# Stick-breaking attention: order of the tensor-engine work within a unit (carry, in-block sums and weighted-value products)

A Trainium2 kernel in raw Bass, reviewed for correctness before it was run.

## The reference

~~~python
import math
import jax, jax.numpy as jnp
from jax import lax
import numpy as np
D_MODEL = 1024
BATCH = 1
SEQ = 1024
DEPTH = 1
HEAD_DIM = 64
DIL_GROUPS = ((128, 1), (512, 4), (2048, 16))
N_DIL_GROUPS = 3
A_HEADS_PER_GROUP = 4
A_HEADS = N_DIL_GROUPS * A_HEADS_PER_GROUP
A_WIDTH = A_HEADS * HEAD_DIM
A_OUT = A_HEADS_PER_GROUP * HEAD_DIM
SB_HEADS = 8
SB_WIDTH = SB_HEADS * HEAD_DIM
BLOCK = 128
ROPE_THETA = 10000.0
MEM_LEN = 256
X_HEADS = 4
X_HEAD_DIM = 128
X_WIDTH = X_HEADS * X_HEAD_DIM
D_FF = ((8 * D_MODEL // 3 + 127) // 128) * 128
CONV_WIDTH = 3
EPS = 1e-6
IN_COLS = 3 * A_WIDTH + 3 * SB_WIDTH + 2 * D_MODEL
def rms_norm(x, g):
    xf = x.astype(jnp.float32)
    y = xf * lax.rsqrt(jnp.mean(xf * xf, axis=-1, keepdims=True) + EPS)
    return (y * g.astype(jnp.float32)).astype(x.dtype)
def rope(x, pos):
    dh = x.shape[-1]
    half = dh // 2
    inv_freq = 1.0 / (ROPE_THETA ** (jnp.arange(half, dtype=jnp.float32) * (2.0 / dh)))
    ang = pos.astype(jnp.float32)[:, None] * inv_freq[None, :]
    cos = jnp.cos(ang)[None, :, None, :]
    sin = jnp.sin(ang)[None, :, None, :]
    xf = x.astype(jnp.float32)
    x1, x2 = xf[..., :half], xf[..., half:]
    out = jnp.concatenate([x1 * cos - x2 * sin, x2 * cos + x1 * sin], axis=-1)
    return out.astype(x.dtype)
def local_window_attn(q, k, v, n_back):
    n, L, dh = q.shape
    nb = -(-L // BLOCK)
    lp = nb * BLOCK
    pad = lp - L
    qp = jnp.pad(q.astype(jnp.float32), ((0, 0), (0, pad), (0, 0)))
    kp = jnp.pad(k.astype(jnp.float32), ((0, 0), (BLOCK, pad), (0, 0)))
    vp = jnp.pad(v.astype(jnp.float32), ((0, 0), (BLOCK, pad), (0, 0)))
    qb = qp.reshape(n, nb, BLOCK, dh)
    kb = jnp.concatenate([kp[:, :lp].reshape(n, nb, BLOCK, dh),
                          kp[:, BLOCK:].reshape(n, nb, BLOCK, dh)], axis=2)
    vb = jnp.concatenate([vp[:, :lp].reshape(n, nb, BLOCK, dh),
                          vp[:, BLOCK:].reshape(n, nb, BLOCK, dh)], axis=2)
    s = jnp.einsum('nbqd,nbkd->nbqk', qb, kb) * (dh ** -0.5)
    a_idx = jnp.arange(BLOCK)[:, None]
    c_idx = jnp.arange(2 * BLOCK)[None, :]
    dist = a_idx - c_idx + BLOCK
    kpos = jnp.arange(nb)[:, None, None] * BLOCK + c_idx[None] - BLOCK
    mask = ((dist >= 0) & (dist <= n_back))[None] & (kpos >= 0)
    s = jnp.where(mask[None], s, -jnp.inf)
    lse = jax.nn.logsumexp(s, axis=-1)
    p = jnp.exp(s - lse[..., None])
    o = jnp.einsum('nbqk,nbkd->nbqd', p, vb)
    return o.reshape(n, lp, dh)[:, :L], lse.reshape(n, lp)[:, :L]
def dilated_group(q, k, v, dilation, n_back):
    b, s, h, dh = q.shape
    L = s // dilation
    def split(t):
        return t.reshape(b, L, dilation, h, dh).transpose(0, 3, 2, 1, 4).reshape(b * h * dilation, L, dh)
    o, lse = local_window_attn(split(q), split(k), split(v), n_back)
    o = o.reshape(b, h, dilation, L, dh).transpose(0, 3, 2, 1, 4).reshape(b, s, h, dh)
    lse = lse.reshape(b, h, dilation, L).transpose(0, 3, 2, 1).reshape(b, s, h)
    return o, lse
def dilated_mixture(q, k, v):
    b, s = q.shape[0], q.shape[1]
    outs, lses = [], []
    for g, (window, dilation) in enumerate(DIL_GROUPS):
        sl = slice(g * A_HEADS_PER_GROUP, (g + 1) * A_HEADS_PER_GROUP)
        o, l = dilated_group(q[:, :, sl], k[:, :, sl], v[:, :, sl], dilation, window // dilation)
        outs.append(o)
        lses.append(l)
    o = jnp.stack(outs, axis=0)
    wts = jax.nn.softmax(jnp.stack(lses, axis=0), axis=0)
    y = jnp.sum(wts[..., None] * o, axis=0)
    return y.reshape(b, s, A_OUT)
def stick_breaking(q, k, v):
    b, s, h, dh = q.shape
    nb = s // BLOCK
    qf = q.astype(jnp.float32) * (dh ** -0.5)
    kf = k.astype(jnp.float32)
    vf = v.astype(jnp.float32)
    qb = qf.reshape(b, nb, BLOCK, h, dh).transpose(1, 0, 3, 2, 4)
    kpos = jnp.arange(s)
    def block(args):
        qblk, t0 = args
        z = jnp.einsum('bhqd,bshd->bhqs', qblk, kf)
        tq = t0 + jnp.arange(BLOCK)
        mask = kpos[None, :] < tq[:, None]
        log_keep = jnp.where(mask, jax.nn.log_sigmoid(-z), 0.0)
        after = lax.cumsum(log_keep, axis=3, reverse=True) - log_keep
        a = jnp.where(mask, jnp.exp(jax.nn.log_sigmoid(z) + after), 0.0)
        return jnp.einsum('bhqs,bshd->bhqd', a, vf)
    o = lax.map(block, (qb, jnp.arange(nb) * BLOCK))
    return o.transpose(1, 0, 3, 2, 4).reshape(b, s, h * dh)
def memory_cross_attn(n, m, w_xq, w_xkv, w_xo):
    b, s, _ = n.shape
    ml = m.shape[1]
    q = (n @ w_xq).reshape(b, s, X_HEADS, X_HEAD_DIM)
    kv = m @ w_xkv
    k = kv[..., :X_WIDTH].reshape(b, ml, X_HEADS, X_HEAD_DIM)
    v = kv[..., X_WIDTH:].reshape(b, ml, X_HEADS, X_HEAD_DIM)
    sc = jnp.einsum('bshd,bmhd->bhsm', q.astype(jnp.float32), k.astype(jnp.float32)) * (X_HEAD_DIM ** -0.5)
    p = jax.nn.softmax(sc, axis=-1)
    o = jnp.einsum('bhsm,bmhd->bshd', p, v.astype(jnp.float32)).reshape(b, s, X_WIDTH)
    return o.astype(n.dtype) @ w_xo
def conv_gated_mlp(n, w_up, conv_w, conv_b, w_down):
    u = n @ w_up
    c = u.shape[-1]
    u = lax.conv_general_dilated(
        u, conv_w.astype(u.dtype)[:, None, :], window_strides=(1,),
        padding=[(CONV_WIDTH - 1, 0)], dimension_numbers=('NWC', 'WIO', 'NWC'),
        feature_group_count=c) + conv_b.astype(u.dtype)
    gate, val = u[..., :D_FF], u[..., D_FF:]
    return (jax.nn.silu(gate) * val) @ w_down
def first_inputs(seed: int = 0) -> dict:
    key = jax.random.key(seed)
    ks = jax.random.split(key, 20)
    f32 = jnp.float32
    def w(k, shape, fan_in):
        return jax.random.normal(k, shape, f32) * (fan_in ** -0.5)
    def gain(k, shape):
        return 1.0 + 0.02 * jax.random.normal(k, shape, f32)
    L = DEPTH
    return {
        "x": jax.random.normal(ks[0], (BATCH, SEQ, D_MODEL), f32),
        "mem": jax.random.normal(ks[1], (BATCH, MEM_LEN, D_MODEL), f32),
        "ln_mix_g": gain(ks[2], (L, D_MODEL)),
        "w_in": w(ks[3], (L, D_MODEL, IN_COLS), D_MODEL),
        "b_gate": 0.02 * jax.random.normal(ks[4], (L, 2 * D_MODEL), f32),
        "w_branch_a": w(ks[5], (L, A_OUT, D_MODEL), A_OUT),
        "w_branch_b": w(ks[6], (L, SB_WIDTH, D_MODEL), SB_WIDTH),
        "w_out": w(ks[7], (L, D_MODEL, D_MODEL), D_MODEL),
        "ln_x_g": gain(ks[8], (L, D_MODEL)),
        "ln_mem_g": gain(ks[9], (L, D_MODEL)),
        "w_xq": w(ks[10], (L, D_MODEL, X_WIDTH), D_MODEL),
        "w_xkv": w(ks[11], (L, D_MODEL, 2 * X_WIDTH), D_MODEL),
        "w_xo": w(ks[12], (L, X_WIDTH, D_MODEL), X_WIDTH),
        "ln_ffn_g": gain(ks[13], (L, D_MODEL)),
        "w_up": w(ks[14], (L, D_MODEL, 2 * D_FF), D_MODEL),
        "conv_w": w(ks[15], (L, CONV_WIDTH, 2 * D_FF), CONV_WIDTH),
        "conv_b": 0.02 * jax.random.normal(ks[16], (L, 2 * D_FF), f32),
        "w_down": w(ks[17], (L, D_FF, D_MODEL), D_FF),
        "ln_f_g": gain(ks[18], (D_MODEL,)),
    }
def first_block(x, mem, ln_mix_g, w_in, b_gate, w_branch_a, w_branch_b, w_out,
              ln_x_g, ln_mem_g, w_xq, w_xkv, w_xo,
              ln_ffn_g, w_up, conv_w, conv_b, w_down, ln_f_g):
    b, s, _ = x.shape
    pos = jnp.arange(s)
    splits = [A_WIDTH, 2 * A_WIDTH, 3 * A_WIDTH,
              3 * A_WIDTH + SB_WIDTH, 3 * A_WIDTH + 2 * SB_WIDTH, 3 * A_WIDTH + 3 * SB_WIDTH,
              3 * A_WIDTH + 3 * SB_WIDTH + D_MODEL]
    h = x
    for l in range(DEPTH):
        n = rms_norm(h, ln_mix_g[l])
        proj = n @ w_in[l]
        qa, ka, va, qb, kb, vb, ga, gb = jnp.split(proj, splits, axis=-1)
        qa = rope(qa.reshape(b, s, A_HEADS, HEAD_DIM), pos)
        ka = rope(ka.reshape(b, s, A_HEADS, HEAD_DIM), pos)
        va = va.reshape(b, s, A_HEADS, HEAD_DIM)
        ya = dilated_mixture(qa, ka, va).astype(h.dtype) @ w_branch_a[l]
        yb = stick_breaking(qb.reshape(b, s, SB_HEADS, HEAD_DIM),
                            kb.reshape(b, s, SB_HEADS, HEAD_DIM),
                            vb.reshape(b, s, SB_HEADS, HEAD_DIM)).astype(h.dtype) @ w_branch_b[l]
        gate_a = jax.nn.sigmoid(ga + b_gate[l, :D_MODEL])
        gate_b = jax.nn.sigmoid(gb + b_gate[l, D_MODEL:])
        h = h + (gate_a * ya + gate_b * yb) @ w_out[l]
        n = rms_norm(h, ln_x_g[l])
        m = rms_norm(mem, ln_mem_g[l])
        h = h + memory_cross_attn(n, m, w_xq[l], w_xkv[l], w_xo[l])
        n = rms_norm(h, ln_ffn_g[l])
        h = h + conv_gated_mlp(n, w_up[l], conv_w[l], conv_b[l], w_down[l])
    return rms_norm(h, ln_f_g)
CHUNK = 64
N_META = 16
Q_BLOCK = 128
NEG_INF = -1e30
ROPE_BASE = 10000.0
FOX_HEADS = 8
FOX_HEAD_DIM = D_MODEL // (2 * FOX_HEADS)
FOX_WIDTH = FOX_HEADS * FOX_HEAD_DIM
MLA_HEADS = 8
MLA_NOPE_DIM = 64
MLA_ROPE_DIM = 32
MLA_V_DIM = D_MODEL // (2 * MLA_HEADS)
MLA_Q_RANK = D_MODEL // 4
MLA_KV_RANK = D_MODEL // 8
MLA_QK_DIM = MLA_NOPE_DIM + MLA_ROPE_DIM
MLA_WIDTH = MLA_HEADS * MLA_V_DIM
D_MIX = FOX_WIDTH + MLA_WIDTH
IN_SPLITS = (FOX_WIDTH, FOX_WIDTH, FOX_WIDTH, FOX_HEADS, FOX_WIDTH,
             MLA_Q_RANK, MLA_KV_RANK, MLA_ROPE_DIM, MLA_WIDTH)
D_IN = sum(IN_SPLITS)
def _rmsnorm(x, g):
    xf = x.astype(jnp.float32)
    r = lax.rsqrt(jnp.mean(xf * xf, axis=-1, keepdims=True) + EPS)
    return (xf * r * g.astype(jnp.float32)).astype(x.dtype)
def _rope(x, cos, sin):
    half = x.shape[-1] // 2
    x1, x2 = x[..., :half], x[..., half:]
    c, s = cos[None, :, None, :], sin[None, :, None, :]
    return jnp.concatenate([x1 * c - x2 * s, x1 * s + x2 * c], axis=-1)
def _chunk_id(p):
    return jnp.where(p < N_META, 0, 1 + (p - N_META) // CHUNK)
def _chunk_end(p):
    if p < N_META:
        return N_META
    return N_META + ((p - N_META) // CHUNK + 1) * CHUNK
def _block_sweep(q, k, v, scale, key_end, mask_and_bias):
    L = q.shape[1]
    outs = []
    for q0 in range(0, L, Q_BLOCK):
        kend = key_end(q0)
        s = jnp.einsum('bqhd,bkhd->bhqk', q[:, q0:q0 + Q_BLOCK], k[:, :kend]).astype(jnp.float32) * scale
        s = mask_and_bias(s, q0, kend)
        p = jax.nn.softmax(s, axis=-1).astype(v.dtype)
        outs.append(jnp.einsum('bhqk,bkhd->bqhd', p, v[:, :kend]))
    return jnp.concatenate(outs, axis=1)
def _layer(x, norm_pre, norm_post, w_in, b_f, q_norm, w_uq, kv_norm, w_ukv, w_out, cos, sin):
    B, L, _ = x.shape
    h = _rmsnorm(x, norm_pre)
    proj = h @ w_in
    (fq, fk, fv, f_logit, f_gate, c_q, c_kv, k_r, m_gate) = jnp.split(
        proj, np.cumsum(IN_SPLITS)[:-1].tolist(), axis=-1)
    fq = fq.reshape(B, L, FOX_HEADS, FOX_HEAD_DIM)
    fk = fk.reshape(B, L, FOX_HEADS, FOX_HEAD_DIM)
    fv = fv.reshape(B, L, FOX_HEADS, FOX_HEAD_DIM)
    log_f = jax.nn.log_sigmoid((f_logit + b_f).astype(jnp.float32))
    cum = jnp.cumsum(log_f, axis=1).transpose(0, 2, 1)
    def fox_mask_bias(s, q0, kend):
        qpos = q0 + jnp.arange(Q_BLOCK)
        kpos = jnp.arange(kend)
        decay = cum[:, :, q0:q0 + Q_BLOCK, None] - cum[:, :, None, :kend]
        return jnp.where(kpos[None, :] <= qpos[:, None], s + decay, NEG_INF)
    fox = _block_sweep(fq, fk, fv, FOX_HEAD_DIM ** -0.5,
                       lambda q0: q0 + Q_BLOCK, fox_mask_bias)
    fox = fox.reshape(B, L, FOX_WIDTH) * jax.nn.silu(f_gate)
    q = (_rmsnorm(c_q, q_norm) @ w_uq).reshape(B, L, MLA_HEADS, MLA_QK_DIM)
    q = jnp.concatenate([q[..., :MLA_NOPE_DIM], _rope(q[..., MLA_NOPE_DIM:], cos, sin)], axis=-1)
    kv = (_rmsnorm(c_kv, kv_norm) @ w_ukv).reshape(B, L, MLA_HEADS, MLA_NOPE_DIM + MLA_V_DIM)
    k_nope, mv = kv[..., :MLA_NOPE_DIM], kv[..., MLA_NOPE_DIM:]
    k_rope = _rope(k_r[:, :, None, :], cos, sin)
    k = jnp.concatenate([k_nope, jnp.broadcast_to(k_rope, (B, L, MLA_HEADS, MLA_ROPE_DIM))], axis=-1)
    def mla_mask(s, q0, kend):
        cq = _chunk_id(q0 + jnp.arange(Q_BLOCK))
        ck = _chunk_id(jnp.arange(kend))
        return jnp.where(ck[None, :] <= cq[:, None], s, NEG_INF)
    mla = _block_sweep(q, k, mv, MLA_QK_DIM ** -0.5,
                       lambda q0: min(L, _chunk_end(q0 + Q_BLOCK - 1)), mla_mask)
    mla = mla.reshape(B, L, MLA_WIDTH) * jax.nn.silu(m_gate)
    y = jnp.concatenate([fox, mla], axis=-1) @ w_out
    return x + _rmsnorm(y, norm_post)
def second_inputs(seed: int = 0) -> dict:
    key = jax.random.key(seed)
    ks = jax.random.split(key, 14)
    n = jax.random.normal
    f32 = jnp.float32
    return {
        "x": n(ks[0], (BATCH, SEQ, D_MODEL), f32),
        "meta": n(ks[1], (N_META, D_MODEL), f32),
        "norm_pre": 1.0 + 0.05 * n(ks[2], (DEPTH, D_MODEL), f32),
        "norm_post": 1.0 + 0.05 * n(ks[3], (DEPTH, D_MODEL), f32),
        "w_in": n(ks[4], (DEPTH, D_MODEL, D_IN), f32) * D_MODEL ** -0.5,
        "b_f": 2.0 + 0.5 * n(ks[5], (DEPTH, FOX_HEADS), f32),
        "q_norm": 1.0 + 0.05 * n(ks[6], (DEPTH, MLA_Q_RANK), f32),
        "w_uq": n(ks[7], (DEPTH, MLA_Q_RANK, MLA_HEADS * MLA_QK_DIM), f32) * MLA_Q_RANK ** -0.5,
        "kv_norm": 1.0 + 0.05 * n(ks[8], (DEPTH, MLA_KV_RANK), f32),
        "w_ukv": n(ks[9], (DEPTH, MLA_KV_RANK, MLA_HEADS * (MLA_NOPE_DIM + MLA_V_DIM)), f32) * MLA_KV_RANK ** -0.5,
        "w_out": n(ks[10], (DEPTH, D_MIX, D_MODEL), f32) * D_MIX ** -0.5,
    }
def second_block(x, meta, norm_pre, norm_post, w_in, b_f, q_norm, w_uq, kv_norm, w_ukv, w_out):
    B, S, D = x.shape
    L = S + N_META
    Lp = ((L + Q_BLOCK - 1) // Q_BLOCK) * Q_BLOCK
    h = jnp.concatenate([
        jnp.broadcast_to(meta.astype(x.dtype)[None], (B, N_META, D)),
        x,
        jnp.zeros((B, Lp - L, D), x.dtype)], axis=1)
    pos = jnp.arange(Lp, dtype=jnp.float32)
    inv_freq = ROPE_BASE ** (-jnp.arange(0, MLA_ROPE_DIM, 2, dtype=jnp.float32) / MLA_ROPE_DIM)
    ang = pos[:, None] * inv_freq[None, :]
    cos, sin = jnp.cos(ang).astype(x.dtype), jnp.sin(ang).astype(x.dtype)
    for l in range(DEPTH):
        h = _layer(h, norm_pre[l], norm_post[l], w_in[l], b_f[l], q_norm[l], w_uq[l],
                   kv_norm[l], w_ukv[l], w_out[l], cos, sin)
    return h[:, N_META:N_META + S]
def setup_inputs(seed=0):
    out = dict(first_inputs(seed))
    for name, value in second_inputs(seed + 1).items():
        if name != "x":
            out[name + "_2"] = value
    return out
def reference(
    x, mem, ln_mix_g, w_in, b_gate, w_branch_a, w_branch_b, w_out, ln_x_g, ln_mem_g, w_xq,
    w_xkv, w_xo, ln_ffn_g, w_up, conv_w, conv_b, w_down, ln_f_g, meta_2, norm_pre_2,
    norm_post_2, w_in_2, b_f_2, q_norm_2, w_uq_2, kv_norm_2, w_ukv_2, w_out_2,
):
    x = first_block(
        x, mem, ln_mix_g, w_in, b_gate, w_branch_a, w_branch_b, w_out, ln_x_g, ln_mem_g, w_xq,
        w_xkv, w_xo, ln_ffn_g, w_up, conv_w, conv_b, w_down, ln_f_g,
    )
    return second_block(
        x, meta_2, norm_pre_2, norm_post_2, w_in_2, b_f_2, q_norm_2, w_uq_2, kv_norm_2, w_ukv_2,
        w_out_2,
    )
_drawn_inputs = setup_inputs
def setup_inputs(seed=0):
    import zlib
    import numpy as np
    out = dict(_drawn_inputs(seed))
    spreads = {}
    factors = {'ln_mix_g': 3.94,
     'b_gate': 8.0,
     'ln_x_g': 8.0,
     'ln_mem_g': 8.0,
     'q_norm_2': 6.078,
     'kv_norm_2': 3.896,
     'ln_ffn_g': 5.76,
     'conv_b': 6.079}
    for name, (base, spread) in spreads.items():
        noise = np.random.default_rng([zlib.crc32(name.encode()), seed]).standard_normal(out[name].shape)
        drawn = base * np.exp(spread * noise) if base else spread * noise
        out[name] = __import__('jax').numpy.asarray(drawn.astype(out[name].dtype))
    for name, factor in factors.items():
        out[name] = (out[name] * factor).astype(out[name].dtype)
    return out
~~~

## The kernel before

This version passed the check below.

Parts that the change does not touch are left out, as marked.

~~~python
from contextlib import ExitStack
import concourse.bass as bass
from concourse import mybir
F32 = mybir.dt.float32
F32R = mybir.dt.float32r
BF16 = mybir.dt.bfloat16
ACT = mybir.ActivationFunctionType
ALU = mybir.AluOpType
AX_X = mybir.AxisListType.X
P = 128
D = 1024
C = D // P
T = 1024
NT = T // P
HALF = 512
MEM = 256
META = 16
HD = 64
A_GROUPS = 3
A_DIL = (1, 4, 16)
A_WIDTH = 768
SB_WIDTH = 512
X_WIDTH = 512
D_FF = 2816
FOX_WIDTH = 512
KV_CHUNKS = 4
EPS = 1e-6
NEG = -1e30
MW = 192
QA, KA, VA = 0, A_WIDTH, 2 * A_WIDTH
QB, KB, VB = 3 * A_WIDTH, 3 * A_WIDTH + SB_WIDTH, 3 * A_WIDTH + 2 * SB_WIDTH
GA = 3 * A_WIDTH + 3 * SB_WIDTH
GB = GA + D
FQ, FK, FV, FLOG, FGATE = 0, 512, 1024, 1536, 1544
CQ, CKV, KR, MGATE = 2056, 2312, 2440, 2472
# ... lines 36 to 74 left out
SB_PAIRS, SB_UNITS = 4, 24
SB_HIGH = {6: (0, 0, 0), 7: (0, 0, 1), 9: (0, 1, 0), 10: (0, 1, 1), 12: (1, 0, None), 16: (1, 1, None),
           19: (2, 0, None), 22: (2, 1, None)}
SB_LOW = {7: (0, 0), 10: (0, 1), 12: (1, 0), 16: (1, 1)}
SB_SPLIT = {9: ("high", 5), 10: ("low", 5), 16: ("high", 6), 17: ("low", 6), 22: ("high", 7), 23: ("low", 7)}
SB_OUT = (2, 3, 6, 5)
# ... lines 81 to 85 left out
NUP = 2 * D_FF // P
V_BGATE = 7 * C
V_CONVW = V_BGATE + 2 * C
V_CONVB = V_CONVW + 3 * 2 * D_FF // P
V_QN = V_CONVB + 2 * D_FF // P
V_KVN = V_QN + 2
V_BF = V_KVN + 1
V_END = V_BF + 1
# ... lines 94 to 122 left out
A_LAST = (3, 3, 1)
def key_cuts():
    cuts = []
    for t in range(NT):
        end = META + (t + 1) * P
        parts = -(-end // HALF)
        step = -(-end // (4 * parts)) * 4
        cuts.append([(k, min(step, end - k)) for k in range(0, end, step)])
    return cuts
KEY_CUTS = key_cuts()
TWO = ((0, 0, META + P), (1, META + P, META + 2 * P))
def pair_order(metas=True):
# ... lines 135 to 143 left out
    def second(h, x, riders):
# ... lines 145 to 150 left out
        if n >= 2:
            out.append(("lo", n - 2))
        if n >= LAG + 1:
            out.append(("pv",) + (lambda m: (m // 14,) + blocks[m % 14] + (m,))(n - LAG - 1))
# ... lines 155 to 166 left out
    for x in range(14):
        second(1, x, [])
    out.append(("lo", 27))
    for m in range(28 - LAG, 28):
        out.append(("pv", 1) + blocks[m % 14] + (m,))
    assert unit == (FOX_UNITS if metas else MLA_UNITS)
    return out
LAG = 3
MLA_UNITS, FOX_UNITS = 56, 59
THIRD = 348
QN, QP, KN, KVM, VN = range(5)
ROWS = 126
# ... lines 179 to 187 left out
X_UNITS = 16
def program(nc, a, out):
# ... lines 190 to 193 left out
    A_JOBS = list("wwwwwwwwwx") + ["o"] * 6
    A_UNITS = 10 + 10 + 2 + 20
# ... lines 196 to 202 left out
    X_JOBS = list("wwoo") + list("xxxw") * 2
# ... lines 204 to 222 left out
    NTILES = last.w0 + last.iters * last.tiles
    scratch_c = nc.dram_tensor("decay_rows", (2, 8, T + META), F32, kind="Internal").ap()
    scratch_t = nc.dram_tensor("residual_by_token", (T, D), F32, kind="Internal").ap()
    scratch_kv = nc.dram_tensor("memory_keys_values", (2, P, T), F32, kind="Internal").ap()
    scratch_h = nc.dram_tensor("residual_spill", (P, C * T), F32, kind="Internal").ap()
    with ExitStack() as ctx:
        def sem(name):
            return ctx.enter_context(nc.semaphore(name))
        def sb(name, shape, dt=F32, where=ctx):
            return where.enter_context(nc.sbuf_tensor(name, shape, dt))
        h_at = -(-nc.sbuf_base // 32) * 32
        hT = sb("hT", [P, C, T])
        NH = sb("NH", [P, C, T + META], F32R)
        nl_at = -(-nc.sbuf_base // 32) * 32
        NL = sb("NL", [P, C, T + META], F32R)
        w_raw = [sb(f"w_raw{s}", [P, 1024]) for s in range(2)]
        WH = [sb(f"w_high{s}", [P, 1024], F32R) for s in range(2)]
        WL = [sb(f"w_low{s}", [P, 1024], F32R) for s in range(2)]
# ... lines 241 to 262 left out
        sums_w = sb("sums_w", [P, 2, P], F32, first)
        neg_tri, neg_ones = sums_w[:, 0, :], sums_w[:, 1, :]
        xk_at = -(-nc.sbuf_base // 32) * 32
        xkT = sb("xkT", [P, KV_CHUNKS, MEM], F32, first)
        xv_at = -(-nc.sbuf_base // 32) * 32
        xv = sb("xv", [P, 2, X_WIDTH], F32, first)
        with ExitStack() as s:
# ... lines 270 to 273 left out
            MH = sb("mem_high", [P, C, MEM], F32R, s)
            ML = sb("mem_low", [P, C, MEM], F32R, s)
# ... lines 276 to 293 left out
        with ExitStack() as s:
# ... lines 295 to 297 left out
            vS = [sb(f"vS{x}", [P, NT, P], F32, s) for x in range(2)]
            triR = sb("neg_tri_r", [P, P], F32R, s)
            xS = [sb(f"xS{n}", [P, HALF], F32, s) for n in range(4)]
            spH = [sb(f"sb_soft_high{n}", [P, HALF], F32R, s) for n in range(3)]
            spL = [sb(f"sb_soft_low{n}", [P, HALF], F32R, s) for n in range(3)]
            aS = [sb(f"aS{n}", [P, HALF], F32, s) for n in range(3)]
            accS = [sb(f"accS{n}", [P, HALF], F32, s) for n in range(4)]
        with ExitStack() as s:
            YH = sb("y_high", [P, 6, T], F32R, s)
            YL = sb("y_low", [P, 6, T], F32R, s)
# ... lines 308 to 328 left out
        with ExitStack() as s:
# ... lines 330 to 348 left out
            with ExitStack() as s2:
                p32 = sb("probs", [P, 2, HALF], F32, s2)
                VH = sb("v_high", [P, NT + 1, MW], F32R, s2)
                VL = sb("v_low", [P, NT + 1, MW], F32R, s2)
                with ExitStack() as s3:
                    KS = [sb(f"key_parts{h}", [P, T + META], F32R, s3) for h in range(2)]
                    KX = [sb(f"key_rows{h}", [P, T + META], F32R, s3) for h in range(2)]
# ... lines 356 to 375 left out
        PH = [over_h(f"probs_high{n}", [P, HALF]) for n in range(4)]
        PL = [over_h(f"probs_low{n}", [P, HALF]) for n in range(4)]
        q_at = over[0]
        QS = [over_h(f"query_high{h}", [P, T]) for h in range(2)]
        QX = [over_h(f"query_rows{h}", [P, T]) for h in range(2)]
# ... lines 381 to 386 left out
        QH, QL = ([[chunk(t_, 4 * s_ + h, T) for h in range(2)] for s_ in range(2)] for t_ in (NH, NL))
        KH, KL = ([[chunk(t_, 4 * s_ + 2 + h, T + META) for h in range(2)] for s_ in range(2)] for t_ in (NH, NL))
        x_in = [nc.alloc_sbuf_tensor_at(f"x_in{n}", [P, D], F32, offset=nl_at + n * D * 4) for n in range(NT)]
        rows_of = rows_in[0:2] + x_in + rows_in[2:3]
        ps = ctx.enter_context(nc.psum_tensor("ps", [P, 8, HALF], F32))
# ... lines 392 to 455 left out
        rope_in = sem("rope_tables_landed")
        s_abs, s_e, s_l, s_sp, s_tri, s_acc, s_pv = (
            sem(x) for x in ("sb_minus_abs", "sb_exp", "sb_log", "sb_softplus_ready", "sb_sums_done",
                             "sb_carry_ready", "sb_weights_used"))
        s_of = [sem(f"sb_out_taken{x}") for x in range(2)]
        kv_moved = sem("memory_keys_values_moved")
        s_hi, s_lo, s_high, s_set = (
            sem(x) for x in ("sb_soft_high_ready", "sb_soft_low_ready", "sb_query_key_high_ready", "sb_constants_set"))
        def wait_done(eng, st, i, k):
            w, v = st.done(i, k)
            eng.wait_ge(tile_done if w else job_done, v)
        def wait_tile(eng, st, w):
            eng.wait_ge(tile_done, st.tile(0, w) + 1)
# ... lines 469 to 486 left out
        NORMS = {
# ... lines 488 to 501 left out
        UPDATED = {"x": (st_g1, 0, 0), "ffn": (st_x[1], 0, 4), "fin": (st_f1, 0, 0)}
        SUMMED = {"x": ((0, 1, 2), (3, 4)), "ffn": (tuple(range(6)),)}
        ADDS = {name: [c for g in groups for c in g[1:]] for name, groups in SUMMED.items()}
        ADDED = {"x": 0, "ffn": len(ADDS["x"])}
        NORM = {}
        BY_TOKEN = {"mem": square_sums[:, 0:2], "mix": square_sums[:, 2:2 + NT]}
        n_calls = n_chunks = n_split = n_squares = 0
        for name, norm in NORMS.items():
            NORM[name] = (n_calls, n_chunks, n_split, n_squares)
            n_squares += 0 if name in BY_TOKEN else norm[1].shape[1]
            n_calls, n_chunks = n_calls + 1, n_chunks + norm[1].shape[1]
            if not isinstance(norm[5], str):
                n_split += norm[1].shape[1]
        norm_sum = bank[0]
# ... lines 516 to 566 left out
        def std_by_token(act, name):
            sums, call = BY_TOKEN[name], NORM[name][0]
            act.wait_ge(n_ss, 2 if name == "mem" else 2 + NT)
            if call:
                act.wait_ge(n_rs, call)
            nc.scalar.activation(std[:, 0:sums.shape[1]], sums, ACT.Sqrt, scale=1.0 / D, bias=eps[:, :]).then_inc(n_std, 1)
        def norm_sums(pe, name, c):
            st, src, width, _, d, dst, sq_, nrm_ = NORMS[name]
# ... lines 575 to 586 left out
            for t in range(nt):
                mm = nc.tensor.matmul(norm_sum[0:rows, 2 * t:2 * t + 2], src_[:, t * rows:(t + 1) * rows],
                                      gain_sq[:, c, :] if name == "fin" else ones[:, 0:2],
                                      start=(c == n - 1 and t == 0), stop=(c == cs - 1), skip_group_check=True)
                if t >= nt - n:
                    mm.then_inc(sq_used, 1)
        def norm_pe(pe, name, first=0):
            st, src, width, _, d, dst, sq_, nrm_ = NORMS[name]
            call, base, split, squares = NORM[name]
            cs, nt, rows = src.shape[1], max(width // P, 1), min(width, P)
            if name not in BY_TOKEN:
                for c in range(first, cs):
                    norm_sums(pe, name, c)
# ... lines 600 to 614 left out
        def norm_dve(dve, name):
# ... lines 616 to 633 left out
            R = norm_row[:, 0:width]
# ... lines 635 to 665 left out
        def dense(pe, st, i, k, w, xh, xl, kc=C, width=T, ready=None, at=0, step=P, meta=None, parts=None,
                  last_half=None, between={}):
            slot = (st.w0 + w) % 2
            pe.wait_ge(w_ready, st.tile(i, w) + 1)
            wait_pair(pe, st, i, k)
            part = lambda t, c: t[slot][:, at + c * step:at + c * step + P]
            if meta is not None:
                if ready is not None:
                    pe.wait_ge(n_lo, NORM["prem"][2] + C)
                o = meta[0][:, meta[1]:meta[1] + META]
# ... lines 676 to 680 left out
            for h0 in range(0, width, HALF):
                n = min(HALF, width - h0)
                if last_half is not None and h0:
                    pe.wait_ge(*last_half)
                for c in range(kc):
                    if (h0, c) in between:
                        between[h0, c]()
                    if ready is not None and h0 == 0:
                        pe.wait_ge(parts or n_lo, ready + c + 1)
                    mm = three(pair[st.slot(k)][:, h0:h0 + n], part(WH, c), part(WL, c),
                               xh[:, c, h0:h0 + n], xl[:, c, h0:h0 + n], c == 0, c == kc - 1)
            return mm.then_inc(tile_done if st.jobs[k] == "w" else job_done, 1)
        def dense_meta(pe, st, k, w, u):
            slot = (st.w0 + w) % 2
            pe.wait_ge(w_ready, st.tile(0, w) + 1)
            wait_bank(pe, st, 0, u)
            for x in (2, 0, 1):
                lo, hi = x * THIRD, min((x + 1) * THIRD, T + META)
                if x == 0:
                    wait_pair(pe, st, 0, k)
                o = bank[st.bank(u)][:, 0:hi - lo] if x == 2 else pair[st.slot(k)][:, x * HALF:x * HALF + THIRD]
                for c in range(C):
                    cs = slice(c * P, (c + 1) * P)
                    mm = three(o, WH[slot][:, cs], WL[slot][:, cs], NH[:, c, lo:hi], NL[:, c, lo:hi], c == 0, c == C - 1)
                if x == 2:
                    mm.then_inc(unit_done, 1)
# ... lines 707 to 718 left out
        def dense2(pe, st, i, k, w, ready, parts=None, apart=1):
            for x in range(2):
                pe.wait_ge(w_ready, st.tile(i, w + x) + 1)
# ... lines 722 to 733 left out
        def update(pe, st, i, k0, w0, xh, xl, kc, norm=None, last_half=None):
            per = C // kc
            for f in range(C):
                dense(pe, st, i, k0 + f, w0 + f // per, xh, xl, kc=kc, at=(f % per) * P, step=per * P,
                      last_half=None if f else last_half)
                if norm and f >= 2:
# ... lines 740 to 756 left out
        def load_parts(sp, st, i, w, before, parts):
            slot = (st.w0 + w) % 2
            sp.wait_ge(w_ready, st.tile(i, w) - 1)
# ... lines 760 to 765 left out
            sp.dma_start(dst(w_raw[slot]), src).then_inc(w_landed[slot], 16)
        def cols(first, n, chunks=1, step=P):
            return lambda t: t[:, 0:chunks * step].rearrange("p (c n) -> p c n", c=chunks)[:, :, first:first + n]
        def load_tile(sp, st, i, w, *parts):
            slot = (st.w0 + w) % 2
            if not (isinstance(i, int) and st.tile(i, w) < 2):
                sp.wait_ge(w_ready, st.tile(i, w) - 1)
# ... lines 773 to 780 left out
        XS, NM, KV, NX, SB = st_load, st_nmem, st_kv, st_nmix, st_sb
        SBU = sb_units()
        Y_AT = (0, 1) + SB_OUT
# ... lines 784 to 791 left out
        PO, PM, XO = pair_order(), pair_order(False), x_order()
        BLOCKS = [(hf, j) for hf in range(2) for j in range(-1, 4 + 4 * hf)]
        P2_UNIT = [w[-1] for w in PO if w[0] == "p2"]
        M_UNIT = [w[-1] for w in PM if w[0] == "p2"]
        m_last = [max(w[-1] for w in PM if w[0] == "p1" and w[1] == h) for h in range(2)]
        M_JOB = {1: QN, 6: QP, 10: KN, 16: KVM, 21: VN}
        M_HIGH = {3: QN, 10: QP, 12: KN, 18: KVM}
        M_ROTATION = {8: 0, 9: 1}
        M_LOW = {3: [(QN, 0)], 4: [(QN, 1)], 11: [(QP, 0)], 12: [(QP, 1)], 13: [(KN, 0)], 14: [(KN, 1)], 19: [(KVM, 0), (KVM, 1)]}
        M_TAKEN = {9: (0, 0), 17: (0, 1), 23: (1, 0)}
        m_turn = [w[-1] for h in range(2) for w in PM if w[:2] == ("mt", h)]
        SP_, SU = LAT.slot(2), LAT.slot(3)
# ... lines 804 to 810 left out
        def _(sp):
# ... lines 812 to 832 left out
            for p in range(2):
                A = st_a[p]
                for g in range(A_GROUPS):
                    for n, first in enumerate((QA, KA, VA)):
                        col = first + g * 256 + p * P
                        load_tile(sp, A, 0, 3 * g + n, (0, P, w_in[:, :, col:col + P]))
                        if (p, g, n) == (0, 0, 2):
# ... lines 840 to 843 left out
                            sp.wait_ge(tile_done, KV.tile(0, 8))
# ... lines 845 to 970 left out
        def _(pool):
# ... lines 972 to 994 left out
            for N in range(SB_PAIRS * SB_UNITS):
                t, n = divmod(N, SB_UNITS)
                h, half, j, chain, step_ = SBU[n]
                c0 = sb_first(n)
                x = xS[n % 4][:, c0:HALF]
                pool.wait_ge(s_sp, 4 + N + 1)
                pool.wait_ge(s_tri, 4 + N + 1)
                pool.wait_ge(s_acc, 4 + N)
                pool.nop(nofuse=True)
                acc = accS[chain][:, c0:HALF]
                if step_ == 0:
                    nc.gpsimd.memset(accS[chain][:, 0:c0], 0.0)
                    nc.gpsimd.tensor_copy(acc, x).then_inc(s_acc, 1)
                elif j:
# ... lines 1009 to 1027 left out
            pool.wait_ge(tile_done, LAT.tile(0, 4))
# ... lines 1029 to 1059 left out
        def _(act):
# ... lines 1061 to 1086 left out
            for c in range(C):
                if c < 4:
                    key_parts(c)
                if c == 6:
                    act.wait_ge(tile_done, KV.tile(0, 8))
# ... lines 1092 to 1096 left out
            for p in range(2):
                A = st_a[p]
# ... lines 1099 to 1169 left out
            for N in range(SB_PAIRS * SB_UNITS + 2):
                t, n = divmod(N, SB_UNITS)
                if t < SB_PAIRS:
                    c0 = sb_first(n)
                    x = xS[n % 4][:, c0:HALF]
                    act.wait_ge(unit_done, SB.unit(0, N) + 1)
                    act.wait_ge(s_lo, 4 + N - 3)
                    act.wait_ge(s_acc, 4 + N - 3)
                    act.nop(nofuse=True)
# ... lines 1179 to 1183 left out
                if N >= 2:
                    M = N - 2
                    m, b = M % SB_UNITS, SB.bank(M)
                    c0 = sb_first(m)
                    act.wait_ge(s_tri, 4 + M + 1)
                    act.wait_ge(s_pv, 4 + M - 2)
                    nc.scalar.activation(aS[m % 3][:, c0:HALF], bank[b][:, c0:HALF], ACT.Exp).then_inc(unit_free[b], 1)
# ... lines 1191 to 1223 left out
            for p in range(2):
                X = st_x[p]
# ... lines 1226 to 1326 left out
            def attend_act(st, i, q, pb, scale, k_u):
                U = FOX_UNITS * q
# ... lines 1329 to 1353 left out
            for pb in range(4):
                J, U = 6 * pb, FOX_UNITS * pb
# ... lines 1356 to 1429 left out
            def m_numerators(pm, h, half):
                hs = slice(half * HALF, (half + 1) * HALF)
                act.wait_ge(p_pv, (pm + 4) * 28 + 14 * h + (14 if half else 5) + 4)
                if not (h or half):
                    act.wait_ge(p_o, 5 + pm)
                nc.scalar.activation(uF[HD * h:HD * h + HD, hs], pair[SU][HD * h:HD * h + HD, hs], ACT.Copy).then_inc(m_u, 1)
# ... lines 1436 to 1492 left out
            for b in range(4):
                if b < 3:
                    act.wait_ge(y_done, 4 + b)
                else:
                    act.wait_ge(tile_done, OUT.tile(0, 16))
# ... lines 1498 to 1501 left out
        def _(dve):
            nc.vector.memset(eps[:, :], EPS).then_inc(eps_set, 1)
            for free in (s_abs, s_e, s_l, s_sp, s_tri, s_acc, s_pv, s_hi, s_lo):
                nc.vector.sem_inc(free, 4)
            for free, n in ((g_m, 1), (f_lo, 2), (p_pv, 4), (p_lo, 2), (p_o, 1)):
# ... lines 1507 to 1533 left out
            nc.vector.tensor_tensor(gain_sq[:, :, 1:2].rearrange("p a b -> p (a b)"), gain(4), gain(4), ALU.mult)\
                .then_inc(n_fin, 1)
            step = [0]
            def link(ins):
                step[0] += 1
                ins.then_inc(a_dve, 1)
                dve.wait_ge(a_dve, step[0])
            dve.wait_ge(tile_done, KV.w0 + KV.iters * KV.tiles)
            for g in range(A_GROUPS):
# ... lines 1543 to 1614 left out
            for p in range(2):
                A = st_a[p]
# ... lines 1617 to 1643 left out
            for x in range(2):
                for h in range(2):
                    link(nc.vector.memset(sQL[x][h][HD:P, :].bitcast(F32), 0.0))
            link(nc.vector.tensor_copy(triR[:, :], neg_tri))
            nc.vector.sem_inc(s_set, 1)
            def sb_low(t, q, half):
# ... lines 1650 to 1671 left out
            for N in range(SB_PAIRS * SB_UNITS):
# ... lines 1673 to 1678 left out
                dve.wait_ge(s_sp, 4 + N + 1)
                dve.wait_ge(s_tri, 4 + N - 2)
                nc.vector.tensor_copy(spH[n % 3][:, c0:HALF], x).then_inc(s_hi, 1)
                dve.wait_ge(s_hi, 4 + N + 1)
                nc.vector.tensor_tensor(spL[n % 3][:, c0:HALF], x, spH[n % 3][:, c0:HALF].bitcast(F32),
                                        ALU.subtract).then_inc(s_lo, 1)
                if t and n == 0:
                    sb_values(t)
# ... lines 1687 to 1714 left out
            for p in range(2):
                X = st_x[p]
# ... lines 1717 to 1813 left out
            LG = st_log
# ... lines 1815 to 1858 left out
            def attend_dve(st, i, q, pb, out_chunk):
                U = FOX_UNITS * q
# ... lines 1861 to 1866 left out
                for what in PO:
                    if what[0] == "vtm":
# ... lines 1869 to 1874 left out
                        nc.vector.tensor_tensor(dst(VL), src, dst(VH).bitcast(F32), ALU.subtract)\
                            .then_inc(unit_free[b], 1)
                    elif what[0] == "lo":
                        n = what[1]
                        half, j = BLOCKS[n % 14]
# ... lines 1880 to 1925 left out
            for pb in range(4):
                J, U = 6 * pb, FOX_UNITS * pb
# ... lines 1928 to 1945 left out
            for name in ("q", "kv"):
                norm_dve(dve, name)
            def k_rope(src, done, lo, n, parts, free):
                done()
                nc.vector.tensor_tensor(parts[0][0:32, 0:n], src[0:32, 0:n], rope_m[0:32, lo:lo + n], ALU.mult)
                nc.vector.tensor_tensor(parts[1][0:32, 0:n], src[HD:96, 0:n], rope_m[HD:96, lo:lo + n], ALU.mult)\
                    .then_inc(free, 1)
            dve.wait_ge(rope2_in, 48)
# ... lines 1954 to 2025 left out
            def m_denominators(pm, h, half):
                hs = slice(half * HALF, (half + 1) * HALF)
                dve.wait_ge(p_pv, (pm + 4) * 28 + 14 * h + (14 if half else 5) + 4)
                if not (h or half):
                    dve.wait_ge(p_o, 5 + pm)
                nc.vector.tensor_copy(dF[HD * h:HD * h + HD, hs], pair[SU][HD * (1 - h):HD * (1 - h) + HD, hs]).then_inc(m_den, 1)
# ... lines 2032 to 2050 left out
            for pm in range(4):
                pb, seen = pm + 4, 0
                for what in PM:
                    if what[0] == "lo":
                        n = what[1]
                        half, j = BLOCKS[n % 14]
# ... lines 2057 to 2125 left out
            for b in range(2, 4):
                if b < 3:
                    dve.wait_ge(y_done, b + 1)
                else:
                    dve.wait_ge(tile_done, OUT.tile(0, 8))
# ... lines 2131 to 2144 left out
        def _(pe):
# ... lines 2146 to 2164 left out
            for w in range(4):
                slot = (KV.w0 + 4 + w) % 2
                pe.wait_ge(w_ready, KV.tile(0, 4 + w) + 1)
# ... lines 2168 to 2175 left out
            for p in range(2):
                A = st_a[p]
# ... lines 2178 to 2201 left out
                for what in a_order():
# ... lines 2203 to 2243 left out
                                n = P if t % lt == lt - 1 else 2 * P
                                o, mk = b[:, x * 256:x * 256 + n], m_bandT[:, 0:n]
                                sh = shift[h][:, :].rearrange("k (a r) -> k r a", r=A_DIL[g])[
                                    :, t // lt, (t % lt) * P:(t % lt) * P + n]
                            nc.tensor.matmul(o, k_, qA[g][h][:, t * P:t * P + n], start=True, stop=False)
                            nc.tensor.matmul(o, identb, mk, start=False, stop=False)
                            mm = nc.tensor.matmul(o.rearrange("p (r a) -> p r a", r=2) if g == 2 else o,
                                                  sel[:, :], sh, start=False, stop=True)
                        mm.then_inc(unit_done, 1)
                    elif what[0] == "pv":
                        _, h, g, u, n, unit = what
                        k = 10 + 3 * h + g
                        if u == 0:
                            wait_pair(pe, A, 0, k)
                            if g < 2:
                                pe.wait_ge(a_vfree, 2 * p + g + 1)
                            else:
                                wait_freed(pe, A, 0, 9)
                        m = p * 20 + n
                        wait_unit_freed(pe, A, 0, unit)
                        per = 4 if g == 2 else 2
                        lt = NT // A_DIL[g]
                        y = pair[A.slot(k)]
                        for x in range(per):
                            t = per * u + x
                            v_ = vA[g][:, t, 0:P] if h == 0 else vA[g][:, t, HD:MW]
                            own = pA[m % 3][:, x * P:(x + 1) * P] if g == 2 else pA[m % 3][:, x * 256:x * 256 + P]
                            mm = nc.tensor.matmul(y[:, t * P:(t + 1) * P], v_, own,
                                                  start=(g == 2 or t % lt == 0), stop=True, skip_group_check=True)
                            if g < 2 and t % lt != lt - 1:
                                mm = nc.tensor.matmul(y[:, (t + 1) * P:(t + 2) * P], v_,
                                                      pA[m % 3][:, x * 256 + P:x * 256 + 256],
                                                      start=True, stop=False, skip_group_check=True)
                        mm.then_inc(a_pv, 1)
            def project(t, m):
                w, half, c = m // (2 * C), m // C % 2, m % C
                st, tile = (SB, 3 * t + w) if t < SB_PAIRS else (G0, 0)
                slot = (st.w0 + tile) % 2
                if m % (2 * C) == 0:
                    pe.wait_ge(w_ready, st.tile(0, tile) + 1)
                if c == 0:
                    wait_taken(pe, half, 4 * t + w)
                hs, cs = slice(half * HALF, (half + 1) * HALF), slice(c * P, (c + 1) * P)
                mm = three(pair[0][:, hs], WH[slot][:, cs], WL[slot][:, cs], NH[:, c, hs], NL[:, c, hs],
                           c == 0, c == C - 1)
                if c == C - 1 and half:
                    mm.then_inc(tile_done, 1)
                elif c == C - 1 and t < SB_PAIRS:
                    mm.then_inc(job_done, 1)
            def scores(N):
                t, n = divmod(N, SB_UNITS)
                h, half, j, chain, step = SBU[n]
                c0 = sb_first(n)
                if n == 0:
                    for x in range(2):
                        wait_taken(pe, x, 4 * t + 2)
                    if t == 0:
                        pe.wait_ge(s_set, 1)
                wait_bank(pe, SB, 0, N)
                ks, qs = slice(j * P, (j + 1) * P), slice(half * HALF + c0, (half + 1) * HALF)
                o = bank[SB.bank(N)]
                diag = j // 4 == half
                nc.tensor.matmul(o[:, c0:HALF], sK[t % 2][h][:, ks], sQ[t % 2][h][:, qs], start=True, stop=False,
                                 skip_group_check=True)
                mm = nc.tensor.matmul(o[:, c0:HALF], sK[t % 2][h][:, ks], sQL[t % 2][h][:, qs], start=False,
                                      stop=not diag, skip_group_check=True)
                if diag:
                    mm = nc.tensor.matmul(o[:, c0:c0 + P], identb, m_sb, start=False, stop=True,
                                          skip_group_check=True)
                mm.then_inc(unit_done, 1)
            def sums(N):
                t, n = divmod(N, SB_UNITS)
                h, half, j, chain, step = SBU[n]
                c0 = sb_first(n)
                o = bank[SB.bank(N)]
                pe.wait_ge(s_lo, 4 + N + 1)
                nc.tensor.matmul(o[:, c0:HALF], triR[:, :], spH[n % 3][:, c0:HALF], start=False, stop=False,
                                 skip_group_check=True)
                mm = nc.tensor.matmul(o[:, c0:HALF], triR[:, :], spL[n % 3][:, c0:HALF], start=False,
                                      stop=not step, skip_group_check=True)
                if step:
                    before = [m for m in range(n) if SBU[m][3] == chain][-1]
                    lo = c0 + P if j // 4 == half else 0
                    pe.wait_ge(s_acc, 4 + t * SB_UNITS + before + 1)
                    mm = nc.tensor.matmul(o[:, lo:HALF], neg_ones, accS[chain][:, lo:HALF], start=False,
                                          stop=True, skip_group_check=True)
                mm.then_inc(s_tri, 1)
            def products(N):
                t, n = divmod(N, SB_UNITS)
                h, half, j, chain, step = SBU[n]
                c0 = sb_first(n)
                if n == 0:
                    for x in range(2):
                        wait_taken(pe, x, 4 * t + 4)
                if step == 0 and t:
                    pe.wait_ge(s_of[half], t)
                wait_unit_freed(pe, SB, 0, N)
                r0 = HD * h
                nc.tensor.matmul(pair[1][r0:r0 + HD, half * HALF + c0:(half + 1) * HALF],
                                 vS[t % 2][:, j, r0:r0 + HD], aS[n % 3][:, c0:HALF], start=(step == 0),
                                 stop=(j == 0), skip_group_check=True).then_inc(s_pv, 1)
            def turn(t):
                for x in range(2):
                    wait_taken(pe, x, 4 * t + 3)
                for x in range(NT):
                    mm = nc.tensor.transpose(pair[0][:, x * P:(x + 1) * P], vtS[:, x * P:(x + 1) * P], ident)
                mm.then_inc(a_turn, 1)
            for m in range(3 * 2 * C):
                project(0, m)
            scores(0)
            scores(1)
            turn(0)
            done = 0
            for N in range(SB_PAIRS * SB_UNITS + 2):
                t, n = divmod(N, SB_UNITS)
                if N + 2 < SB_PAIRS * SB_UNITS:
                    scores(N + 2)
                if t == SB_PAIRS:
                    products(N - 2)
                    continue
                if n == 0:
                    done = 0
                early, late = sb_pieces(t + 1, n)
                for m in range(done, early):
                    project(t + 1, m)
                sums(N)
                if N >= 2:
                    products(N - 2)
                for m in range(max(done, early), late):
                    project(t + 1, m)
                done = max(done, early, late)
                if n == SB_UNITS - 1 and t < SB_PAIRS - 1:
                    turn(t + 1)
            def branches(st, i, k, w):
                dense(pe, st, i, k, w, YH[:, 0:2, :], YL[:, 0:2, :], kc=2)
                dense(pe, st, i, k + 1, w, YH[:, 2:6, :], YL[:, 2:6, :], kc=4, at=256)
            pe.wait_ge(s_of[0], SB_PAIRS)
            dense(pe, G0, 0, 1, 1, NH, NL, last_half=(s_of[1], SB_PAIRS))
            pe.wait_ge(y_low, 6)
            branches(G0, 0, 2, 2)
            with pe.Fori(0, G.iters) as i:
                dense(pe, G, i, 0, 0, NH, NL)
                pe.wait_ge(g_m, i + 2)
                update(pe, G, i, 1, 1, mixH, mixL, 1)
                dense(pe, G, i, 9, 2, NH, NL)
                branches(G, i, 10, 3)
            busy(bank[0], 28)
            pe.wait_ge(g_m, G.iters + 2)
            update(pe, G1, 0, 0, 0, mixH, mixL, 1, "x")
            norm_pe(pe, "x", 6)
            for p in range(2):
                X = st_x[p]
                if p == 0:
                    dense2(pe, X, 0, 0, 0, NORM["x"][2])
                else:
                    for h in range(2):
                        dense(pe, X, 0, h, h, NH, NL)
                pe.wait_ge(kv_moved, 64)
                for what in XO:
                    kind, h, x, unit = what
                    if kind == "s":
                        wait_freed(pe, X, 0, h)
                        wait_bank(pe, X, 0, unit)
                        for t in (2 * x, 2 * x + 1):
                            mm = nc.tensor.matmul(bank[X.bank(unit)][:, (t % 2) * MEM:(t % 2 + 1) * MEM],
                                                  qX[h][:, t * P:(t + 1) * P], xkT[:, 2 * p + h, :], start=True, stop=True)
                        mm.then_inc(unit_done, 1)
                    elif kind == "t":
                        pe.wait_ge(x_scl, 8 * p + 4 * h + 2 * x + 2)
                        for j in range(2):
                            wait_bank(pe, X, 0, unit + j)
                            for t in range(4):
                                mm = nc.tensor.transpose(bank[X.bank(unit + j)][:, t * P:(t + 1) * P],
                                                         pX[x][:, t, j * P:(j + 1) * P], ident)
                            mm.then_inc(unit_done, 1)
                    else:
                        if x == 0:
                            wait_pair(pe, X, 0, 2 + h)
                        hs = slice(x * HALF, (x + 1) * HALF)
                        for j in range(2):
                            wait_unit_freed(pe, X, 0, x_turn[h, x] + j)
                            mm = nc.tensor.matmul(pair[X.slot(2 + h)][:, hs], xv[:, j, (2 * p + h) * P:(2 * p + h + 1) * P],
                                                  pT[2 * x + j][:, :], start=(j == 0), stop=(j == 1))
                        mm.then_inc(x_pv, 1)
                pe.wait_ge(x_ol, 4 * p + 3)
                update(pe, X, 0, 4, 2, oH, oL, 2, "ffn" if p else None, last_half=(x_ol, 4 * p + 4))
            norm_pe(pe, "ffn", 6)
            dense2(pe, F0, 0, 0, 0, NORM["ffn"][2])
            for k in range(2, 4):
                dense(pe, F0, 0, k, k, NH, NL)
            with pe.Fori(0, FFN.iters) as i:
                dense(pe, FFN, i, 0, 0, NH, NL)
                pe.wait_ge(f_lo, i * 2 + 4)
                update(pe, FFN, i, 1, 1, aH, aL, 2)
                for k in range(1, 4):
                    dense(pe, FFN, i, 8 + k, 2 + k, NH, NL)
            busy(bank[0], 32)
            pe.wait_ge(f_lo, FFN.iters * 2 + 4)
            update(pe, F1, 0, 0, 0, aH, aL, 2, "fin")
            norm_pe(pe, "fin", 6)
            dense2(pe, GT0, 0, 0, 0, NORM["fin"][2])
            for t in range(NT):
                wait_pair(pe, GT0, 0, 2 + t)
                for c in range(C):
# ... lines 2448 to 2457 left out
            def attend_pe(st, i, q, pb, first_pass, second_pass, m_q, m_k, k_v, k_u, ready, rows_gap):
                U = FOX_UNITS * q
                def passes(o, parts, more):
                    for n, (l, r) in enumerate(parts):
                        mm = nc.tensor.matmul(o, l, r, start=(n == 0), stop=(n == len(parts) - 1 and not more))
                    return mm
                for what in PO:
                    if what[0] in ("k", "v", "vtm", "lo"):
                        continue
                    h, unit = what[1], what[-1]
# ... lines 2468 to 2518 left out
            for pb in range(4):
                J, U = 6 * pb, FOX_UNITS * pb
# ... lines 2521 to 2555 left out
            def m_project(pm, j):
# ... lines 2557 to 2566 left out
                s0, s1 = MLA.tile(pm, 0) % 2, MLA.tile(pm, 1) % 2
                if j in (QN, KN):
                    pe.wait_ge(w_ready, MLA.tile(pm, 0) + 1)
                else:
                    pe.wait_ge(w_ready, MLA.tile(pm, 1) + 1)
# ... lines 2572 to 2585 left out
                else:
# ... lines 2587 to 2590 left out
                    pe.wait_ge(tile_done, MLA.tile(pm, 1) + 1)
# ... lines 2592 to 2601 left out
            for pm in range(4):
# ... lines 2603 to 2608 left out
                def passes(o, parts, more):
                    for n, (l, r) in enumerate(parts):
                        mm = nc.tensor.matmul(o, l, r, start=(n == 0), stop=(n == len(parts) - 1 and not more))
                    return mm
                def first_pass(h, qs, ks):
# ... lines 2614 to 2618 left out
                for what in PM:
                    if what[0] == "lo":
                        continue
                    h, unit = what[1], what[-1]
# ... lines 2623 to 2690 left out
            for g in range(2):
                for c in range(C):
                    n = C * g + c
                    slot = (OUT.w0 + n) % 2
                    pe.wait_ge(w_ready, OUT.tile(0, n) + 1)
# ... lines 2696 to 2708 left out
_INS = ["x", "mem", "ln_mix_g", "w_in", "b_gate", "w_branch_a", "w_branch_b", "w_out", "ln_x_g", "ln_mem_g", "w_xq",
# ... lines 2710 to 2745 left out
def kernel(**inputs):
# ... lines 2747 to 2751 left out
    for name, value in [(n, inputs[n]) for n in _INS] + [("vecs", vectors(inputs))] + sorted(constants().items()):
        value = np.ascontiguousarray(value)
        arrays[f"in_{name}"] = value
        views[name] = nc.dram_tensor(f"in_{name}", value.shape, mybir.dt.from_np(value.dtype),
                                     kind="ExternalInput").ap()
    out = nc.dram_tensor("out", (T, D), F32, kind="ExternalOutput").ap()
# ... lines 2758 to 2761 left out
~~~

## The change

The stick-breaking loop finishes each block of scores by adding the negative running softplus sums to it in PSUM. The change issues the carry from later key blocks (`neg_ones` times `accS`) ahead of the wait for the split softplus, since the carry is usually ready sooner. It also issues `products(N - 2)` before `sums(N)`, so the tensor engine has useful work while `spH` and `spL` are being made. The arithmetic is unchanged apart from the order of the terms in the accumulation.

~~~diff
--- before.py
+++ after.py
@@ -2315,20 +2315,19 @@
                 t, n = divmod(N, SB_UNITS)
                 h, half, j, chain, step = SBU[n]
                 c0 = sb_first(n)
                 o = bank[SB.bank(N)]
-                pe.wait_ge(s_lo, 4 + N + 1)
-                nc.tensor.matmul(o[:, c0:HALF], triR[:, :], spH[n % 3][:, c0:HALF], start=False, stop=False,
-                                 skip_group_check=True)
-                mm = nc.tensor.matmul(o[:, c0:HALF], triR[:, :], spL[n % 3][:, c0:HALF], start=False,
-                                      stop=not step, skip_group_check=True)
                 if step:
                     before = [m for m in range(n) if SBU[m][3] == chain][-1]
                     lo = c0 + P if j // 4 == half else 0
                     pe.wait_ge(s_acc, 4 + t * SB_UNITS + before + 1)
-                    mm = nc.tensor.matmul(o[:, lo:HALF], neg_ones, accS[chain][:, lo:HALF], start=False,
-                                          stop=True, skip_group_check=True)
-                mm.then_inc(s_tri, 1)
+                    nc.tensor.matmul(o[:, lo:HALF], neg_ones, accS[chain][:, lo:HALF], start=False,
+                                     stop=False, skip_group_check=True)
+                pe.wait_ge(s_lo, 4 + N + 1)
+                nc.tensor.matmul(o[:, c0:HALF], triR[:, :], spH[n % 3][:, c0:HALF], start=False, stop=False,
+                                 skip_group_check=True)
+                nc.tensor.matmul(o[:, c0:HALF], triR[:, :], spL[n % 3][:, c0:HALF], start=False,
+                                 stop=True, skip_group_check=True).then_inc(s_tri, 1)
             def products(N):
                 t, n = divmod(N, SB_UNITS)
                 h, half, j, chain, step = SBU[n]
                 c0 = sb_first(n)
@@ -2365,11 +2364,11 @@
                     done = 0
                 early, late = sb_pieces(t + 1, n)
                 for m in range(done, early):
                     project(t + 1, m)
-                sums(N)
                 if N >= 2:
                     products(N - 2)
+                sums(N)
                 for m in range(max(done, early), late):
                     project(t + 1, m)
                 done = max(done, early, late)
                 if n == SB_UNITS - 1 and t < SB_PAIRS - 1:
~~~

## The check

The check is the build for the chip, then a run in the instruction-level simulator with its race detector on. The run must end, and the outputs must be finite and agree with the reference within bounds. The ways it can end:

A. it passes
B. a data race: two accesses to the same memory (SBUF, PSUM or DRAM) that nothing orders, a PSUM bank conflict among them
C. a semaphore race: a wait that different increments can meet, or an increment or clear that is not ordered with a wait and can change what the wait sees
D. deadlock or hang: instructions wait on each other for ever, whether the build finds the cycle, the simulator stops, or the run times out
E. NaN or inf turns up in an output or on the way
F. wrong values: finite, but they differ from the reference by more than the check allows
G. a read of memory that was never written or still holds another tile's data, or an access out of bounds
H. the build refuses the kernel: no space, an operand or instruction that the hardware rules do not allow, or a check of the builder such as low-precision accumulation
I. the chip stops the program with an error

## The review, before the run

**Raw scores in the unit bank (least trusted).** `scores(N)` leaves z in `bank[SB.bank(N)]` and signals `unit_done`. Softplus is made from that bank, and `sums(N)` then accumulates into the same bank. The old code opened with `pe.wait_ge(s_lo, 4 + N + 1)`. `spL` is the end of the softplus chain, so this one wait put every reader of raw z before the first write. The new code issues the `neg_ones` matmul after only `s_acc >= 4 + t * SB_UNITS + before + 1`. That covers Pool's update for an earlier unit of the chain and says nothing about readers of unit N.

What else orders those readers?

- **ACT reader.** In its trip N, ACT reads bank N and later issues `Exp` for M = N-2, which increments `unit_free`. `products(N - 2)` waits for that through `wait_unit_freed`, and ACT runs in order. With products moved ahead of sums, ACT's read is covered.
- **DVE reader.** The semaphores form a four-stage chain: `sb_minus_abs`, `sb_exp`, `sb_log`, `sb_softplus_ready`. This is max(z,0) + ln(1+exp(-|z|)). The five hidden ACT lines fit abs, exp and ln with two waits. The max term needs z, which is only in PSUM, and must be added to the log. GpSimd cannot reach PSUM, so this falls to DVE, in the hidden lines just before `dve.wait_ge(s_sp, 4 + N + 1)`. That DVE instruction waits for `s_l` of unit N and reads bank N.

Take a unit N with `step > 0`. Once ACT's log is done, DVE may read the bank. ACT meanwhile goes on to `Exp` of N-2 and frees that bank. PE passes `products(N - 2)`, finds `s_acc` already met, and writes `o[:, lo:HALF]`. The newest DVE event that PE has surely seen is `s_lo` from `sums(N - 1)`, meaning `spL` of N-1, which precedes the DVE read of unit N. Nothing orders the two.

The PSUM page of the Trainium skill says a TensorE write and a VectorE read of one bank and quadrant at the same time collide. If the write lands first, max(z,0) is computed from z minus the carry, which is also wrong. Every unit after the first of a chain is exposed, 20 of 24 per pair if there are four chains.

**Deadlock.** `products(N - 2)` needs ACT's `Exp` of N-2, which needs `s_tri` of N-2 and `s_pv >= 4 + M - 2`. Both come from earlier PE trips. With four unit banks, `scores(N + 2)` already waits for the same release. `wait_taken(pe, x, 4 * t + 4)` depends on `sb_values(t)`, which for t > 0 DVE runs at n = 0. `s_of[half]` is taken in hidden code. It would cycle only if the taker needs `sums(24t + 2)`, which is unlikely.

**Checked and safe.**
- `accS`: Pool updates only after `s_tri >= 4 + N + 1`. The carry read precedes the matmul that increments `s_tri`, and PE completes in order.
- `spH`/`spL`: both are still read after `s_lo`. DVE reuses a slot after `s_tri >= 4 + N - 2`.
- `aS`: products run earlier, so `s_pv` only comes sooner.
- Counts: one `s_tri` and one `s_pv` per unit as before. The two tail trips still run `products(N - 2)` alone.
- Flags: `start=True` belongs only to the first score matmul, and `lo >= c0`, so the carry adds onto written columns. `stop` moves to the `spL` matmul.
- Numerics: only the fp32 summation order changes.
- Shapes, dtypes and space are unchanged.

The forecast rests on DVE taking the max term from PSUM. If ACT alone read the bank, the change would be sound.

A 0.19, B 0.63, C 0.01, D 0.06, E 0.01, F 0.08, G 0.01, H 0.01, I 0.00

Forecast: B

## The result

The version failed with a data race.

~~~text
PsumBankConflict: PSUM bank conflict (core 0): PE WRITE(ps) and the earlier DVE READ(ps) both use PSUM bank 4, partitions 0-31, and nothing orders them: the earlier instruction is DVE instruction #244 and engine PE is only synchronized with DVE instructions through #243. Two engines may not access one 2048-byte PSUM bank within the same 32-partition quadrant at the same time, reads included and whether or not their bytes overlap (here partitions 0-127 on DVE and 0-127 on PE): the bank is one single-ported RAM per partition and the hardware does not arbitrate. On trn2 the NEFF runs to completion and NRT reports TRAINIUM_NC_ERROR_TYPE_PSUM_COLLISION (NRT_EXEC_COMPLETED_WITH_ERR, code 1004), a colliding read can return corrupted data and a colliding Activation or DVE write is mostly dropped; measured for every pairing of a PE write, an Activation read or write and a DVE read or write in one block, clean across quadrants and across banks. Order the two with a semaphore wait, or put them on different banks. (neuron-cc's scheduler fences such pairs, in a pass concourse does not run; Tile serializes the accesses to each PSUM bank.)
Prior Instruction I-5682 : DVE TensorScalarPtr wait:S[sb_log]>=9 out=[dt.float32@xS0_set+256:[[512, 128], [1, 256]]] in=[dt.float32@ps_set+2304:[[4096, 128], [1, 256]], 0, dt.float32@xS0_set+256:[[512, 128], [1, 256]]] op0=AluOpType.max reverse0=False op1=AluOpType.add reverse1=False apply_transpose=False is_tensor_scalar_addr=False is_scalar_tensor_tensor=True is_tensor_tensor_scan=False negate_second_output=False  update:S[sb_softplus_ready]++1
Current Instruction I-11150 :  PE Matmult wait:S[sb_carry_ready]>=7 out=[dt.float32@ps_set+2432:[[4096, 128], [1, 128]]] in=[dt.float32@accS0_set+384:[[512, 128], [1, 128]], dt.float32@sums_w_set+128:[[256, 128], [1, 128]]] start_tensor_calc=False stop_tensor_calc=False tile_size=(128, 128) tile_position=(0, 0) 
~~~

## The repair

A later version passed the same check. Against the failing version:

~~~diff
--- before.py
+++ after.py
@@ -2313,18 +2313,19 @@
                 mm.then_inc(unit_done, 1)
             def sums(N):
                 t, n = divmod(N, SB_UNITS)
                 h, half, j, chain, step = SBU[n]
                 c0 = sb_first(n)
                 o = bank[SB.bank(N)]
                 if step:
                     before = [m for m in range(n) if SBU[m][3] == chain][-1]
                     lo = c0 + P if j // 4 == half else 0
+                    pe.wait_ge(s_sp, 4 + N + 1)
                     pe.wait_ge(s_acc, 4 + t * SB_UNITS + before + 1)
                     nc.tensor.matmul(o[:, lo:HALF], neg_ones, accS[chain][:, lo:HALF], start=False,
                                      stop=False, skip_group_check=True)
                 pe.wait_ge(s_lo, 4 + N + 1)
                 nc.tensor.matmul(o[:, c0:HALF], triR[:, :], spH[n % 3][:, c0:HALF], start=False, stop=False,
                                  skip_group_check=True)
                 nc.tensor.matmul(o[:, c0:HALF], triR[:, :], spL[n % 3][:, c0:HALF], start=False,
                                  stop=True, skip_group_check=True).then_inc(s_tri, 1)
             def products(N):
~~~

## Why

**The fault.** In `sums(N)` the carry matmul was moved ahead of `pe.wait_ge(s_lo, 4 + N + 1)`. Its only remaining wait inside `sums` is `pe.wait_ge(s_acc, 4 + t * SB_UNITS + before + 1)`, which speaks of an earlier unit of the chain. The destination `o = bank[SB.bank(N)]` still holds the raw scores of unit N, and DVE reads those to finish the softplus.

**The unit in the message.** The PE instruction waits for `S[sb_carry_ready]>=7`. With t = 0, 4 + before + 1 = 7 gives before = 2. The DVE instruction waits for `S[sb_log]>=9`. With the starting count of 4 from `nc.vector.sem_inc(free, 4)`, that is unit 4, and 4 % 4 = 0 matches the `xS0` it reads and writes.

The offsets agree. `ps_set+2304` is 4 * 512 + 256, so DVE reads bank 4 from column 256, which is `c0`. `ps_set+2432` is column 384, which is `lo = c0 + P` on a diagonal block. The carry therefore adds into columns 384 to 511 of what DVE reads, so the bytes overlap as well as the bank.

**Why nothing orders them.** The DVE instruction computes max(z, 0) plus the log term into `xS` and increments `sb_softplus_ready`. Pool's `s_acc` for unit 2 follows `s_sp` and `s_tri` of unit 2, so it covers DVE only up to there. `sums(3)` waited for `s_lo` of unit 3, which is DVE's `spL` of that unit. The tool places PE's knowledge at DVE #243 and the reader at #244, consistent with `spL` of unit 3 coming just before the read of unit 4. Before the change, the `s_lo` wait for unit N stood before the first write. DVE issues `spL` after the softplus instruction and makes it from that result, so the bank read was finished.

**The repair.** The added line is `pe.wait_ge(s_sp, 4 + N + 1)`, placed before the carry. For unit 4 it asks for `s_sp >= 9`, the count that the very DVE read in the message produces. That instruction itself waits for the log, so the ACT work behind the log is ordered too. This is a real cure: the carry of a unit cannot start before that unit's DVE read of raw z is done.

The wait also adds no dependency cycle. The failing version already waited in the same call of `sums` for `s_lo`, which comes later on the same engine, and the repaired version passed. The carry may still overlap the making of `spH` and `spL`.

**Lines that have nothing to do with it.** The repair keeps `products(N - 2)` ahead of `sums(N)`, keeps `stop=True` on the `spL` matmul, and keeps the `s_acc` wait. The repaired version passed with all of them. Units with `step == 0` issue no carry, and their first write still follows `s_lo`.

**Not settled.** The run stops at one conflict. It does not show how many other carry units were exposed, nor what values would have come out.

## On a chip

Yes, it would do harm if the two accesses met in time: the Trainium skill's PSUM page says a TensorE write and a VectorE read of the same bank and quadrant are not arbitrated, that the run ends with status 1004, and that the read can return wrong data. By the code, even without a same-cycle collision, a carry that lands first makes DVE take the max of z minus the carry in columns 384 to 511. Neither effect was run on a chip.

## The review in hindsight

The review was right about both the letter and the cause. The deciding step was to ask who still reads the unit's bank once the first write no longer follows `s_lo`, and to treat ACT and DVE separately. On the review's reading of the code ACT is covered by `products(N - 2)` through `unit_free`, which the run, stopping at the DVE conflict, neither confirmed nor denied; DVE was not covered.

The DVE reader's own line is among those left out. The review inferred it from the semaphore names and from the fact that GpSimd cannot reach PSUM, and said that its forecast rested on this. The message confirms it: a DVE `TensorScalarPtr` with `max` then `add`, reading `ps_set`, waiting for `sb_log` and updating `sb_softplus_ready`. The review's bound, that the newest DVE event PE had surely seen was `spL` of N-1, agrees with the tool's "through #243".

## What to carry to other kernels

When a matmul that accumulates into a PSUM bank is moved ahead of a wait, list every engine that still reads the bank's earlier contents and find which wait covers each one. A wait named for one operand may also be the only thing that protects the destination. A semaphore that makes the moved matmul's input ready need not order the readers of its output bank: here `s_acc` spoke of an earlier unit and left the DVE read of unit 4 unordered. For each reading engine, check that some wait before the write covers its last read: here the version with the `s_sp` wait passed the check, and by the code it still lets the carry run before `s_lo`.
